# A change to a kernel

A Trainium2 kernel in Tile for eight cores. Each change is traced through the code before it is run; then its result is given, and at the end why.

## The inputs

From the reference program:

~~~python
D_MODEL = 1024
BATCH = 1
SEQ = 256
DEPTH = 2
GRID_W = 64
CTX_LEN = 256
EPS = 1e-6
HG_HEADS = 4
HG_DK = 128
HG_DV = 128
HG_WIDTH = HG_HEADS * HG_DV
HG_CHUNK = 64
MLA_HEADS = 8
MLA_NOPE = 64
MLA_ROPE = 32
MLA_V = 64
MLA_Q_RANK = 384
MLA_KV_RANK = 256
MLA_WIDTH = MLA_HEADS * MLA_V
MLA_SCALE = (MLA_NOPE + MLA_ROPE) ** -0.5
Q_BLOCK = 128
ROPE_THETA = 10000.0
N_EXPERTS = 16
N_GROUPS = 4
EXPERTS_PER_GROUP = N_EXPERTS // N_GROUPS
TOP_K = 2
D_EXPERT = 512
MOE_BLOCK = 128
IN_SPLITS = (HG_HEADS * HG_DK, HG_WIDTH, HG_HEADS * HG_DK, HG_HEADS * HG_DK, HG_WIDTH,
             MLA_Q_RANK, MLA_KV_RANK + MLA_ROPE, D_MODEL, D_MODEL)
IN_DIM = sum(IN_SPLITS)
kernel_name = 'hybrid_hgrn2_mla_grouped_moe_dit'
_drawn_inputs = setup_float32
def setup_float32(seed: int = 0) -> dict:
    key = jax.random.key(0)
    ks = jax.random.split(key, 25)
    nrm = lambda k, shape, scale: jax.random.normal(k, shape, jnp.float32) * scale
    gain = lambda k, shape: 1.0 + 0.1 * jax.random.normal(k, shape, jnp.float32)
    return {
        'x': nrm(ks[0], (BATCH, SEQ, D_MODEL), 1.0),
        'c': nrm(ks[1], (BATCH, D_MODEL), 1.0),
        'ctx': nrm(ks[2], (BATCH, CTX_LEN, D_MODEL), 1.0),
        'c_ctx': nrm(ks[3], (D_MODEL,), 1.0),
        'w_mod': nrm(ks[4], (DEPTH, D_MODEL, 6 * D_MODEL), 0.5 * D_MODEL ** -0.5),
        'b_mod': nrm(ks[5], (DEPTH, 6 * D_MODEL), 0.02),
        'norm1_g': gain(ks[6], (DEPTH, D_MODEL)),
        'norm2_g': gain(ks[7], (DEPTH, D_MODEL)),
        'w_in': nrm(ks[8], (DEPTH, D_MODEL, IN_DIM), D_MODEL ** -0.5),
        'gamma_fwd': nrm(ks[9], (DEPTH, HG_HEADS * HG_DK), 1.0),
        'gamma_bwd': nrm(ks[10], (DEPTH, HG_HEADS * HG_DK), 1.0),
        'hg_norm_g': gain(ks[11], (DEPTH, HG_WIDTH)),
        'q_norm_g': gain(ks[12], (DEPTH, MLA_Q_RANK)),
        'kv_norm_g': gain(ks[13], (DEPTH, MLA_KV_RANK)),
        'w_uq': nrm(ks[14], (DEPTH, MLA_Q_RANK, MLA_HEADS * (MLA_NOPE + MLA_ROPE)), MLA_Q_RANK ** -0.5),
        'w_ukv': nrm(ks[15], (DEPTH, MLA_KV_RANK, MLA_HEADS * (MLA_NOPE + MLA_V)), MLA_KV_RANK ** -0.5),
        'w_pa': nrm(ks[16], (DEPTH, HG_WIDTH, D_MODEL), HG_WIDTH ** -0.5),
        'w_pb': nrm(ks[17], (DEPTH, MLA_WIDTH, D_MODEL), MLA_WIDTH ** -0.5),
        'w_o': nrm(ks[18], (DEPTH, D_MODEL, D_MODEL), D_MODEL ** -0.5),
        'w_router': nrm(ks[19], (D_MODEL, N_EXPERTS), D_MODEL ** -0.5),
        'router_bias': nrm(ks[20], (N_EXPERTS,), 0.01),
        'w_gate_e': nrm(ks[21], (DEPTH, N_EXPERTS, D_MODEL, D_EXPERT), D_MODEL ** -0.5),
        'w_up_e': nrm(ks[22], (DEPTH, N_EXPERTS, D_MODEL, D_EXPERT), D_MODEL ** -0.5),
        'w_down_e': nrm(ks[23], (DEPTH, N_EXPERTS, D_EXPERT, D_MODEL), D_EXPERT ** -0.5),
        'final_g': gain(ks[24], (D_MODEL,)),
    }
def setup_float32(seed=0):
    import zlib
    import numpy as np
    out = dict(_drawn_inputs(seed))
    spreads = {}
    factors = {'q_norm_g': 8.0, 'kv_norm_g': 8.0, 'gamma_fwd': 3.076, 'gamma_bwd': 2.742}
    for name, (base, spread) in spreads.items():
        noise = np.random.default_rng([zlib.crc32(name.encode()), seed]).standard_normal(out[name].shape)
        drawn = base * np.exp(spread * noise) if base else spread * noise
        out[name] = jnp.asarray(drawn.astype(out[name].dtype))
    for name, factor in factors.items():
        out[name] = (out[name] * factor).astype(out[name].dtype)
    return out
def setup_inputs():
    return {k: jnp.asarray(v).astype(jnp.bfloat16) for k, v in setup_float32(0).items()}
~~~

## The kernel

This version passes the check below. Parts that the changes do not touch are left out, as marked.

~~~python
import numpy as np
import ml_dtypes
import concourse.bass as bass
from concourse import mybir
from concourse.kernels.custom_comms.mesh import tile_mesh_allgather_device, tile_mesh_alltoall_device
F32 = mybir.dt.float32
BF = mybir.dt.bfloat16
FH = mybir.dt.float16
U8 = mybir.dt.uint8
U32 = mybir.dt.uint32
A = mybir.AluOpType
AF = mybir.ActivationFunctionType
AX = mybir.AxisListType
RG = [list(range(8))]
ALL8 = ("core_a", "core_b", "hbm")
EPS = 1e-6
SCALE = 96 ** -0.5
C_Q, C_V, C_F, C_G, C_DQ, C_KV, C_PE, C_GA, C_GB, C_END = 0, 128, 256, 384, 512, 896, 1152, 1216, 1344, 1472
def input_shard_spec():
    e = (None, ALL8, None, None)
# ... lines 21 to 27 stand in the diff
        "w_up_e": e,
        "w_down_e": e,
    }
def _tables():
    bf = ml_dtypes.bfloat16
    ident = np.eye(128, dtype=np.float32)
    masks = np.zeros((128, 8, 128), np.uint8)
    s = np.arange(128)[:, None]
    t = np.arange(128)[None, :]
# ... lines 37 to 50 left out
    ropeq = np.concatenate([np.ones((64, 512), np.float32), cos, sin], 0)
    ropek = np.concatenate([cos, sin], 0)
    ksum = np.zeros((64, 128), np.float32)
    for i in range(32):
        for a in (0, 32):
            for b in (64, 96):
                ksum[a + i, b + i] = 1.0
    per = np.zeros((8, 128, 8), np.float32)
    for r in range(8):
        d = r % 2
        per[r, :, 0] = 1.0 - d
        per[r, :, 1] = d
# ... lines 63 to 72 stand in the diff
        self.tc, self.nc, self.ins, self.outs = tc, tc.nc, ins, outs
    def ps(self, shape, dt=F32):
        return self.psp.tile(shape, dt, tag="ps", name="ps")
    def sb(self, shape, dt, name, tag=None):
        b = name.split('#')[0]
        if b in WALIAS:
            return self.wp.tile(shape, dt, name=b, tag=WALIAS[b])
        return self.sbp.tile(shape, dt, name=b, tag=ALIAS.get(b, b))
    def wt(self, shape, dt, name):
        return self.wp.tile(shape, dt, name=name, tag=name)
    def run(self):
        tc, nc = self.tc, self.nc
        with tc.tile_pool(name="c", bufs=1) as self.cp, tc.tile_pool(name="w", bufs=1) as self.wp, \
# ... lines 86 to 110 stand in the diff
        p = c["per"]
        self.mf, self.mb, self.rm, self.hmf, self.hmb = (p[:, i:i + 1] for i in range(5))
        ones = self.cp.tile([128, 128], BF, name="ones")
        nc.vector.memset(ones[:], 1.0)
        self.ones = ones
        epst = self.cp.tile([128, 1], F32, name="epst")
        nc.vector.memset(epst[:], EPS)
        self.eps = epst
        zin = self.sb([64, 1024], BF, "zin")
# ... lines 120 to 122 left out
        rows = {}
        o = [0]
        def put(key, src, n):
            nc.scalar.dma_start(out=vr[o[0]:o[0] + n, :], in_=src)
            rows[key] = o[0]
            o[0] += n
        nc.vector.memset(vr[:], 0.0)
        put("c_ctx", ins["c_ctx"][:].rearrange("(t p) -> t p", p=128), 8)
        put("c", ins["c"][0].rearrange("(t p) -> t p", p=128), 8)
        put("n1", ins["norm1_g"][:].rearrange("l (t p) -> (l t) p", p=128), 16)
# ... lines 133 to 140 stand in the diff
            o[0] += 2
        rb = self.sb([32, 16], BF, "rb")
        self.rbt = self.cp.tile([64, 16], F32, name="rbt")
        vb = self.sb([96, 128], BF, "vb")
        nc.scalar.dma_start(out=vb[:], in_=ins["b_mod"][:].rearrange("l (t p) -> (l t) p", p=128))
        pt = self.ps([128, 512], BF)
        nc.tensor.transpose(pt[:, 0:128], vr[:], c["ident_b"][:])
        nc.tensor.transpose(pt[:, 128:224], vb[:], c["ident_b"][0:96, 0:96])
        vec = self.cp.tile([128, 224], F32, name="vec")
        nc.vector.tensor_copy(vec[:], pt[:, 0:224])
        self.vec = lambda key, i, n=1: vec[:, rows[key] + i:rows[key] + i + n]
# ... lines 152 to 159 left out
        iota = self.cp.tile([64, 16], F32, name="iota")
        nc.gpsimd.iota(iota[:], [[1, 16]], base=0, channel_multiplier=0, allow_small_or_imprecise_dtypes=True)
        self.iota = iota
        th = self.sb([128, 16], F32, "cth")
        nc.scalar.activation(th[:], vec[:, 0:16], AF.Tanh, scale=0.5)
        sc = self.sb([128, 16], F32, "csc")
        nc.vector.scalar_tensor_tensor(sc[:], th[:], 1.0, vec[:, 0:16], A.add, A.mult)
        scb = self.sb([128, 2, 16], FH, "scb")
# ... lines 168 to 200 stand in the diff
        for i, nm in enumerate(("gamma_fwd", "gamma_bwd")):
            nc.vector.tensor_tensor(d[:, i:i + 1], self.vec(nm, 1), self.vec(nm, 0), A.subtract)
        nc.vector.tensor_scalar(d[:, 0:1], d[:, 0:1], self.mf, None, A.mult)
        nc.vector.scalar_tensor_tensor(d[:, 2:3], d[:, 1:2], self.mb, d[:, 0:1], A.mult, A.add)
        nc.scalar.activation(d[:, 3:4], d[:, 2:3], AF.Tanh, scale=0.5)
        nc.vector.memset(lb[:, 0:2], 0.5)
        nc.vector.tensor_scalar(lb[:, 3:4], d[:, 3:4], -0.25, 0.25, A.mult, A.add)
        nc.vector.tensor_scalar(lb[:, 2:3], lb[:, 3:4], -1.0, 1.0, A.mult, A.add)
        nc.vector.tensor_scalar(lb[:, 4:8], lb[:, 0:4], -1.0, None, A.mult)
        nc.vector.tensor_scalar(lb[:, 4:5], lb[:, 4:5], 1.0, None, A.add)
        nc.vector.tensor_scalar(lb[:, 6:7], lb[:, 6:7], 1.0, None, A.add)
        self.lb = lb
        pz = self.ps([128, 8, 64], BF)
        for t in range(8):
            nc.tensor.transpose(pz[:, t, :], zin[:, 128 * t:128 * t + 128], c["ident_b"][0:64, 0:64])
# ... lines 216 to 229 stand in the diff
        n = ns * 32
        sq = self.sb([128, 8, n], BF, "nsq#%d" % n)
        nc.scalar.activation(sq[:].rearrange("p t (s c) -> p t s c", s=ns), z, AF.Square)
        pp = self.ps([128, n])
        for t in range(8):
            nc.tensor.matmul(pp[:], lhsT=self.ones[:], rhs=sq[:, t, :], start=t == 0, stop=t == 7)
        r = self.rstd(pp[:], [128, n], 1024, "nr#%d" % n)
        h = self.sb([128, 8, ns, 32], F32, "nh#%d" % n)
        rb = r[:].rearrange("p (o s c) -> p o s c", o=1, s=ns).to_broadcast([128, 8, ns, 32])
        nc.vector.tensor_tensor(h[:], z, rb, A.mult)
        hb = self.sb([128, 8, ns, 32], out_dt, name)
        if shift is None:
            nc.vector.tensor_tensor(hb[:], h[:], amul.unsqueeze(3).to_broadcast([128, 8, ns, 32]), A.mult)
        else:
            nc.vector.tensor_tensor(h[:], h[:], amul.unsqueeze(3).to_broadcast([128, 8, ns, 32]), A.mult)
            nc.vector.tensor_tensor(hb[:], h[:], shift.unsqueeze(3).to_broadcast([128, 8, ns, 32]), A.add)
        return hb
    def make_amul(self, l, key, m, segs, name):
        nc = self.nc
        a = self.sb([128, 8, len(segs)], F32, name)
        g = self.vec(key, 8 * l, 8)
# ... lines 251 to 275 stand in the diff
            nc.gpsimd.tensor_copy(dst[:, :, :, h], src[:, :, :, 1 - h])
# ... lines 277 to 330 stand in the diff
        ns = len(qsegs)
# ... lines 332 to 343 stand in the diff
            lo = None
            if g is None:
                nc.scalar.activation(hi[:], src, AF.Copy)
            else:
                nc.scalar.activation(hi[:], src, AF.Copy, scale=g)
            if hp:
                lo = self.sb(shape, FH, name + "l")
                if g is None:
                    nc.vector.tensor_tensor(lo[:], src, hi[:], A.subtract)
                else:
                    nc.vector.scalar_tensor_tensor(lo[:], src, g, hi[:], A.mult, A.subtract)
            return [hi, lo] if hp else [hi]
        def fl(ap):
            return ap.rearrange("p (s t) -> p s t", t=256)[:, :, ::-1]
        gsend = self.sb([128, 8, 2, ns, 32], F32, "gsend#%d" % ns)
        asend = self.sb([128, 8, 2, ns, 32], FH, "asend#%d" % ns)
        pf = proj(C_F, 128)
        t1 = self.sb([128, 512], F32, "t1")
        t2 = self.sb([128, 512], F32, "t2")
# ... lines 363 to 366 left out
        Kd = self.sb([128, 512], FH, "Kd")
# ... lines 368 to 378 left out
        vT = self.sb([128, 512], FH, "vT")
        flipsel(vT[:], pv[:], 512)
        Qd = self.sb([128, nq], FH, "Qd#%d" % nq)
# ... lines 382 to 384 left out
            nc.tensor.transpose(ptv[:, 128 * i:128 * i + 128], vT[:, 128 * i:128 * i + 128], self.c["ident_h"][:])
        Vt = self.sb([128, 4, 128], FH, "Vt")
# ... lines 387 to 396 left out
                nc.vector.tensor_tensor(att[:], pa[:], self.c["ident_b"][:].unsqueeze(1).to_broadcast([128, nch, 128]), A.mult)
# ... lines 398 to 400 left out
        tot = f[:]
        for li in range(1, 8):
# ... lines 403 to 413 left out
            tot = nt[:]
        ptk = self.ps([128, 512], FH)
        for i in range(3):
            nc.tensor.transpose(ptk[:, 128 * i:128 * i + 128], Kd[:, 128 * i:128 * i + 128], self.c["ident_h"][:])
# ... lines 418 to 422 left out
        S = self.sb([128, 3, 128], F32, "S")
# ... lines 424 to 427 left out
        nc.vector.tensor_copy(Sb[:], S[:])
        po = self.ps([128, nq])
        for j, ch in enumerate(qch):
            cs = slice(128 * j, 128 * j + 128)
            nc.tensor.matmul(po[:, cs], lhsT=Vt[:, ch, :], rhs=att[:, j, :], start=True, stop=ch == 0)
            if ch > 0:
                nc.tensor.matmul(po[:, cs], lhsT=Sb[:, ch - 1, :], rhs=Qd[:, cs], start=False, stop=True)
        tm = self.rp.tile([128, 512], FH, tag="ftmp", name="ftmp")
# ... lines 436 to 495 stand in the diff
            pz = self.ps([128, nk])
            nc.tensor.matmul(pz[:], lhsT=qT[:, 128 * j:128 * j + 128], rhs=kT[:, 0:nk], start=True, stop=True)
            st = self.rp.tile([128, 4], F32, tag="st", name="st")
            nc.vector.tensor_reduce(st[:, 0:1], pz[:], AX.X, A.max)
            nc.vector.tensor_scalar(st[:, 1:2], st[:, 0:1], -SCALE, None, A.mult)
            P = self.rp.tile([128, 512], F32, tag="P", name="P")
            nc.scalar.activation(P[:, 0:nk], pz[:], AF.Exp, bias=st[:, 1:2], scale=SCALE, accum_out=st[:, 2:3])
            nc.vector.reciprocal(st[:, 3:4], st[:, 2:3])
# ... lines 504 to 507 left out
                nc.tensor.transpose(pt[:, i, :], Pn[:, 128 * i:128 * i + 128], self.c["ident_f" if hp else "ident_h"][:])
# ... lines 509 to 513 left out
        msend = self.sb([128, 8, ns, 32], F32, "m_send#%d" % l)
# ... lines 515 to 517 left out
        pg = proj(C_G, 128, not last)
        for s in range(ns):
            nc.scalar.activation(asend[:, :, 1, s, :], pg[:, 256 * s:256 * s + 256].rearrange("p (S c) -> p S c", c=32),
                                 AF.Copy, scale=self.rm)
        for i, col in enumerate((C_GA, C_GB)):
            pg = proj(col, 128, not last, i == 1)
            for s in range(ns):
                nc.scalar.activation(gsend[:, :, i, s, :], pg[:, 256 * s:256 * s + 256].rearrange("p (S c) -> p S c", c=32),
# ... lines 526 to 540 stand in the diff
        nc.vector.tensor_tensor(og[:], av[:, :, 0, 0:2, :], av[:, :, 1, 0:2, :], A.add)
        mv = mrecv[:].rearrange("p (k e) c -> p k e c", e=2)
        nc.vector.tensor_tensor(mmf[:], mv[:, :, 0, :], mv[:, :, 1, :], A.add)
        mm = split(mmf[:], [128, 4, n], "mm")
        osq = self.sb([128, 4, n], BF, "osq#%d" % n)
        nc.scalar.activation(osq[:], og[:, :, 0, :], AF.Square)
        gt = self.sb([128, 4, n], F32, "gt#%d" % n)
        nc.scalar.activation(gt[:], og[:, :, 1, :], AF.Tanh, scale=0.5)
        pss = self.ps([128, 4 * n])
        nc.tensor.matmul(pss[:], lhsT=self.ones[:], rhs=osq[:].rearrange("p k c -> p (k c)"), start=True, stop=True)
        ro = self.rstd(pss[:], [128, 4 * n], 128, "ro#%d" % n)
        nc.vector.scalar_tensor_tensor(gt[:], gt[:], 1.0, og[:, :, 1, :], A.add, A.mult)
        hg = self.sb([128, 4], F32, "hgh")
        nc.vector.tensor_scalar(hg[:], self.vec("hg", 4 * l, 4), 0.5, None, A.mult)
        nc.vector.tensor_tensor(gt[:], gt[:], hg[:].unsqueeze(2).to_broadcast([128, 4, n]), A.mult)
        nc.vector.tensor_tensor(gt[:], gt[:], ro[:].rearrange("p (k c) -> p k c", k=4), A.mult)
        aa = self.sb([128, 4, n], FH, "aa#%d" % n)
        nc.vector.tensor_tensor(aa[:], gt[:], og[:, :, 0, :], A.mult)
        def small_mm(wt, nk, rhs):
            pp = self.ps([128, 8, n])
            for t in range(8):
                for j, rh in enumerate(rhs):
                    for k in range(nk):
# ... lines 564 to 569 stand in the diff
        mx2 = self.sb([128, 8, n], F32, "mxb#%d" % n)
        mxs = self.sb([128, 8, n], F32, "mxs#%d" % n)
        nc.vector.scalar_tensor_tensor(mx2[:], grecv[:, :, 1, :], 1.0, pB[:], A.add, A.mult)
        nc.vector.scalar_tensor_tensor(mx[:], grecv[:, :, 0, :], 1.0, pA[:], A.add, A.mult)
        nc.vector.tensor_tensor(mxs[:], mx[:], mx2[:], A.add)
        mxb = split(mxs[:], [128, 8, n], "mxc")
        pY = small_mm(wo, 8, mxb)
        zs = self.z[:, :, qsegs[0]:2, :]
        g2 = self.sb([128, 8, ns], F32, "g2#%d" % ns)
        nc.vector.tensor_scalar(g2[:], self.modv(l, 2, qsegs), 0.5, None, A.mult)
        zt = self.sb([128, 8, ns, 32], F32, "zt#%d" % ns)
        bc = lambda v: v.unsqueeze(3).to_broadcast([128, 8, ns, 32])
# ... lines 582 to 596 stand in the diff
            pc = self.ps([128, N])
            for r in range(8):
                nc.tensor.matmul(pc[:, n * r:n * r + n], lhsT=crecv[:, r, e:e + 1].to_broadcast([n, 128]),
                                 rhs=self.c["ident_f"][0:n, 0:n], start=True, stop=True)
            nc.vector.tensor_scalar(cb[:, e, :], pc[:], 0.5, None, A.mult)
        act = self.sb([128, 8, N], FH, "act#%d" % ns)
        for e in range(2):
            for ft in range(4):
                pp = []
# ... lines 606 to 611 left out
                tt = self.rp.tile([128, N], F32, tag="P", name="tt")
# ... lines 613 to 617 left out
        ysend = self.sb([128, 8, 8, n], FH, "ysend#%d" % ns)
        for t in range(8):
            py = self.ps([128, N])
            for k in range(8):
                nc.tensor.matmul(py[:], lhsT=dw[k // 4][:, k % 4, 128 * t:128 * t + 128], rhs=act[:, k, :],
                                 start=k == 0, stop=k == 7)
            dst = ysend[:, :, t, :]
            src = py[:].rearrange("p (S c) -> p S c", c=n)
            if t % 2:
                nc.scalar.activation(dst, src, AF.Copy)
# ... lines 628 to 641 stand in the diff
        hv = h2[:].rearrange("p t s c -> p t (s c)")
        for t in range(8):
            nc.tensor.matmul(pl[:], lhsT=hv[:, t, :], rhs=self.wrf[:, t, :], start=t == 0, stop=t == 7)
        sc = self.sb([n, 16], F32, "r_sc#%d" % n)
        nc.scalar.activation(sc[:], pl[:], AF.Tanh, scale=0.5)
        nc.vector.tensor_scalar(sc[:], sc[:], 0.5, 0.5, A.mult, A.add)
        sel = self.sb([n, 16], F32, "r_sel#%d" % n)
        nc.vector.tensor_tensor(sel[:], sc[:], self.rbt[0:n, :], A.add)
# ... lines 650 to 652 left out
        mn = t[:, 1, :].rearrange("p (g j) -> p g j", j=2)
# ... lines 654 to 686 left out
    def final(self):
        nc = self.nc
        a = self.vec("fin", 0, 8).unsqueeze(2)
        h = self.norm(self.z[:, :, 1:2, :], 1, a, None, BF, "hfin")
        pt = self.ps([32, 1024], BF)
        for t in range(8):
            nc.tensor.transpose(pt[:, 128 * t:128 * t + 128], h[:, t, 0, :], self.c["ident_b"][:])
# ... lines 694 to 700 stand in the diff
~~~

## The check

Each version is built for the chip and then run in the instruction-level simulator with its race detector on. The run must end, and the outputs must be finite and agree with the reference within bounds. A version can fail by a data race, a semaphore race, a deadlock, NaN or inf, wrong values, a read of memory that it has not written, or a refusal by the build. The simulator fills memory that was never written with NaN and refuses most reads of bytes that still belong to an earlier tile. Tile gives a tile its slot at its first write; tiles of one tag take their slots in the order in which the code first writes them, while other ready work may be reordered; a deadlock over slots is found when the kernel is built.

## Change 1, to the kernel above

~~~diff
--- before.py
+++ after.py
@@ -21,7 +21,6 @@
     return {
         "x": (None, ALL8, None),
         "ctx": (None, ALL8, None),
-        "w_mod": (None, None, ALL8),
         "w_uq": (None, None, ALL8),
         "w_ukv": (None, None, None),
         "w_gate_e": e,
@@ -63,10 +62,15 @@
         per[r, 64 * d:64 * d + 64, 2] = 1.0
         per[r, :, 3] = 0.5 * (1.0 - d)
         per[r, :, 4] = 0.5 * d
-    return dict(ident_f=ident, ident_b=ident.astype(bf), ident_h=ident.astype(np.float16), masks=masks, ropeq=ropeq.astype(np.float16),
-                ropek=ropek.astype(np.float16), ksum=ksum.astype(bf), per=per)
+    ropeown = np.zeros((8, 64, 64), np.float32)
+    for r in range(8):
+        ropeown[r, :, 0:32] = ropek[:, 32 * r:32 * r + 32]
+        ropeown[r, :, 32:64] = ropek[:, 256 + 32 * r:256 + 32 * r + 32]
+    return dict(ident_f=ident, ident_b=ident.astype(bf), ident_h=ident.astype(np.float16), masks=masks, ropeq=ropeq,
+                ropeown=ropeown, ksum=ksum.astype(bf), per=per)
+DBG = None
 ALIAS = {"og": "t1", "mxs": "t1", "mx": "t2", "mxb": "f", "zt": "kvsq", "nh": "rkv", "h2": "rq", "hA": "hT",
-         "fs": "zin", "cb": "gsend", "aa": "Kd", "mmf": "vT", "mmh": "kpeh", "mml": "kpel", "mxch": "dq0h", "mxcl": "dq0l", "mrecv": "dqs", "h1f": "kpf", "gt": "q", "ro": "Qd", "h2b": "Vt"}
+         "fs": "zin", "cb": "gsend", "aa": "Kd", "mmf": "vT", "h1f": "t1", "h1l": "t2", "gt": "q", "ro": "Qd", "h2b": "Vt"}
 WALIAS = {"act": "wpa", "ysend": "wpb", "yr": "wo"}
 class K:
     def __init__(self, tc, ins, outs):
@@ -86,25 +90,27 @@
                 tc.tile_pool(name="s", bufs=1) as self.sbp, tc.tile_pool(name="r", bufs=2) as self.rp, \
                 tc.tile_pool(name="p", bufs=8, space=bass.MemoryType.PSUM) as self.psp:
             self.setup()
+            self.load_attn(0, 0)
             for l in range(2):
                 self.layer(l)
             self.final()
     def setup(self):
         nc, ins = self.nc, self.ins
+        self.gate = None
         self.pid = nc.sync.partition_id()
         self.head = self.pid // 2
         self.dir = self.pid % 2
         T = _tables()
         c = {}
         for k, v in T.items():
-            if k == "per":
-                d = nc.inline_tensor(v, name="tab_per")
-                t = self.cp.tile([128, 8], F32, name="c_per")
+            if k in ("per", "ropeown"):
+                d = nc.inline_tensor(v, name="tab_" + k)
+                t = self.cp.tile(list(v.shape[1:]), F32, name="c_" + k)
                 nc.sync.dma_start(out=t[:], in_=d[bass.ds(self.pid, 1), :, :].rearrange("a p c -> p (a c)"))
             else:
                 d = nc.inline_tensor(v, name="tab_" + k)
-                t = self.cp.tile(list(v.shape), mybir.dt.from_np(v.dtype) if hasattr(mybir.dt, "from_np") else
-                                 {np.dtype(np.float32): F32, np.dtype(np.uint8): U8, np.dtype(np.float16): FH}.get(v.dtype, BF), name="c_" + k)
+                t = self.cp.tile(list(v.shape), {np.dtype(np.float32): F32, np.dtype(np.uint8): U8,
+                                                 np.dtype(np.float16): FH}.get(v.dtype, BF), name="c_" + k)
                 nc.scalar.dma_start(out=t[:], in_=d[:])
             c[k] = t
         self.c = c
@@ -133,8 +139,10 @@
         put("n2", ins["norm2_g"][:].rearrange("l (t p) -> (l t) p", p=128), 16)
         put("fin", ins["final_g"][:].rearrange("(t p) -> t p", p=128), 8)
         put("hg", ins["hg_norm_g"][:].rearrange("l (t p) -> (l t) p", p=128), 8)
-        put("qn", ins["q_norm_g"][:].rearrange("l (t p) -> (l t) p", p=128), 6)
-        put("kvn", ins["kv_norm_g"][:].rearrange("l (t p) -> (l t) p", p=128), 4)
+        rows["mn"] = o[0]
+        for l in range(2):
+            put("qn", ins["q_norm_g"][l].rearrange("(t p) -> t p", p=128), 3)
+            put("kvn", ins["kv_norm_g"][l].rearrange("(t p) -> t p", p=128), 2)
         for nm in ("gamma_fwd", "gamma_bwd"):
             nc.sync.dma_start(out=vr[o[0]:o[0] + 2, :], in_=ins[nm][:, bass.ds(self.head * 128, 128)])
             rows[nm] = o[0]
@@ -168,33 +176,10 @@
         nc.vector.tensor_scalar(scb[:, 0, :], sc[:], 0.5, None, A.mult)
         nc.vector.scalar_tensor_tensor(scb[:, 1, :], sc[:], 0.5, scb[:, 0, :], A.mult, A.subtract)
         scb = scb[:].rearrange("p h (s t) -> p h s t", s=2)
-        pm = self.ps([128, 2, 6, 4])
-        for l in range(2):
-            wm = []
-            for hf in range(2):
-                t = self.wp.tile([128, 4, 768], BF, name="wm", tag=("wpa", "wpb", "wd0", "wd1")[2 * l + hf])
-                nc.sync.dma_start(out=t[:], in_=ins["w_mod"][l, 512 * hf:512 * hf + 512].rearrange("(t p) c -> p t c", p=128))
-                wm.append(t)
-            for i in range(6):
-                for k in range(8):
-                    nc.tensor.matmul(pm[:, l, i, :], lhsT=wm[k // 4][:, k % 4, 128 * i:128 * i + 128], rhs=scb[:, :, :, k],
-                                     start=k == 0, stop=k == 7)
-        msend = self.sb([128, 24], F32, "msend")
-        mlo = self.sb([128, 24], F32, "mlo")
-        mv = msend[:].rearrange("p (a s) -> p a s", s=2)
-        pmv = pm[:].rearrange("p l i (h s) -> p (l i) h s", h=2)
-        nc.vector.tensor_copy(mlo[:].rearrange("p (a s) -> p a s", s=2), pmv[:, :, 1, :])
-        nc.vector.tensor_tensor(mv, pmv[:, :, 0, :], mlo[:].rearrange("p (a s) -> p a s", s=2), A.add)
-        mall = self.sb([128, 8, 24], F32, "mall")
-        tile_mesh_allgather_device(self.tc, mall[:], msend[:], "R p f -> S p R f", replica_groups=RG)
-        self.mod = []
-        mv = mall[:].rearrange("p r (l i s) -> p l s r i", l=2, i=6)
-        for l in range(2):
-            m = self.cp.tile([128, 2, 48], F32, name=f"mod{l}")
-            for s in range(2):
-                nc.vector.tensor_tensor(m[:, s, :].rearrange("p (r i) -> p r i", i=6), mv[:, l, s],
-                                        vec[:, 128 + 48 * l:128 + 48 * l + 48].rearrange("p (r i) -> p r i", i=6), A.add)
-            self.mod.append(m)
+        self.scb = scb
+        self.mod = [self.cp.tile([128, 2, 48], F32, name=f"mod{l}") for l in range(2)]
+        self.modbias = lambda l, i, n: vec[:, 128 + 48 * l + i:128 + 48 * l + i + n]
+        self.mod_part("a", [(0, 0, 2)])
         self.lbA, self.lbB, self.lbA1, self.lbB1 = [], [], [], []
         lb = self.cp.tile([128, 8], F32, name="lb")
         d = self.sb([128, 4], F32, "lbd")
@@ -216,14 +201,67 @@
         z = self.cp.tile([128, 8, 2, 32], F32, name="z")
         nc.vector.tensor_copy(z[:].rearrange("p t s c -> p (t s c)"), pz[:].rearrange("p t c -> p (t c)"))
         self.z = z
+    def mod_part(self, tag, parts):
+        nc, ins = self.nc, self.ins
+        tot = sum(n for _, _, n in parts)
+        pm = self.ps([128, tot, 4])
+        j = 0
+        for pi, (l, g0, n) in enumerate(parts):
+            wm = self.wp.tile([128, 8, 128 * n], BF, name="wm", tag={"a": ("wd0",), "b": ("wd1", "wg1", "wu1")}[tag][pi])
+            self.dma(out=wm[:], in_=ins["w_mod"][l, :, bass.ds(self.pid * (128 * n) + g0 * 128, 128 * n)].rearrange("(t p) c -> p t c", p=128))
+            for i in range(n):
+                for k in range(8):
+                    nc.tensor.matmul(pm[:, j, :], lhsT=wm[:, k, 128 * i:128 * i + 128], rhs=self.scb[:, :, :, k],
+                                     start=k == 0, stop=k == 7)
+                j += 1
+        msend = self.sb([128, tot, 2], F32, "ms" + tag)
+        mlo = self.sb([128, tot, 2], F32, "mlo" + tag)
+        nc.vector.tensor_copy(mlo[:], pm[:, :, 2:4])
+        last = nc.vector.tensor_tensor(msend[:], pm[:, :, 0:2], mlo[:], A.add)
+        mall = self.sb([128, 8, tot, 2], F32, "mall" + tag)
+        self.xchg([("ag", mall[:].rearrange("p r i s -> p r (i s)"), msend[:].rearrange("p i s -> p (i s)"))])
+        j = 0
+        for l, g0, n in parts:
+            for s in range(2):
+                nc.vector.tensor_tensor(self.mod[l][:, s, g0:g0 + 8 * n].rearrange("p (r i) -> p r i", i=n),
+                                        mall[:, :, j:j + n, s],
+                                        self.modbias(l, g0, 8 * n).rearrange("p (r i) -> p r i", i=n), A.add)
+            j += n
+        return last
+    def dma(self, out, in_):
+        i = self.nc.sync.dma_start(out=out, in_=in_)
+        if self.gate is not None:
+            self.tc.add_manual_dep(i.ins, self.gate.ins.name,
+                                   mybir.DependencyInfo(mybir.DependencyClass.Sync, mybir.DependencyReason.DATA), reason="gate")
+        return i
+    def xchg(self, ops):
+        with self.tc.collective(replica_groups=RG, shared_outs=[o for _, o, _ in ops], sems=1) as cc:
+            (recv,) = cc.sems
+            tot = 0
+            for kind, o, i in ops:
+                if kind == "ag":
+                    tot += cc.remote_dma_broadcast_einops(o, i, remote_sem=recv, repeat="R p f -> S p R f")
+                else:
+                    tot += cc.remote_dma_broadcast_einops(o, i, remote_sem=recv, rearrange="R p S f -> S p R f")
+            cc.wait_inc(recv, tot, acquire=[o for _, o, _ in ops])
     def modv(self, l, m, segs):
         v = self.mod[l][:].rearrange("p s (m d) -> p m d s", d=8)[:, m]
         return v[:, :, segs[0]:segs[-1] + 1]
+    def rsqrt(self, r, x, nm):
+        nc = self.nc
+        I32 = mybir.dt.int32
+        nc.vector.tensor_scalar(r.bitcast(I32), x.bitcast(I32), -0.5, 1597463007.0, A.mult, A.add)
+        t = self.rp.tile([128, 512], F32, tag="nwt", name="nwt")[0:r.shape[0], 0:r.shape[1]]
+        for _ in range(3):
+            nc.vector.tensor_tensor(t, r, r, A.mult)
+            nc.vector.scalar_tensor_tensor(t, t, -0.5, x, A.mult, A.mult)
+            nc.vector.scalar_tensor_tensor(r, t, 1.5, r, A.add, A.mult)
     def rstd(self, psum_ap, shape, n, name):
         nc = self.nc
         r = self.sb(shape, F32, name)
-        nc.scalar.activation(r[:], psum_ap, AF.Sqrt, scale=1.0 / n, bias=self.eps[0:shape[0], :])
-        nc.vector.reciprocal(r[:], r[:])
+        x = self.sb(shape, F32, name + "x")
+        nc.vector.tensor_scalar(x[:], psum_ap, 1.0 / n, EPS, A.mult, A.add)
+        self.rsqrt(r[:], x[:], name)
         return r
     def norm(self, z, ns, amul, shift, out_dt, name):
         nc = self.nc
@@ -251,25 +289,33 @@
         nc.vector.scalar_tensor_tensor(a[:], self.modv(l, m, segs), 1.0,
                                        g.unsqueeze(2).to_broadcast([128, 8, len(segs)]), A.add, A.mult)
         return a
-    def load_attn(self, l):
+    def dump(self, name, ap, shape, dt):
+        if DBG is None: return
+        d = DBG(name, shape, dt)
+        self.nc.sync.dma_start(out=d[:], in_=ap)
+    def load_attn(self, l, part):
         nc, ins = self.nc, self.ins
-        w = self.wt([128, 8, C_END], BF, "win")
         W = ins["w_in"]
+        if part == 0:
+            self.w = self.wt([128, 8, C_END], BF, "win")
+        w = self.w
         def ld(dst, off, n):
-            nc.sync.dma_start(out=w[:, :, dst:dst + n], in_=W[l, :, bass.ds(off, n)].rearrange("(t p) c -> p t c", p=128))
-        ld(C_F, self.dir * 512 + self.head * 128 + 1024, 128)
+            self.dma(out=w[:, :, dst:dst + n], in_=W[l, :, bass.ds(off, n)].rearrange("(t p) c -> p t c", p=128))
+        if part == 0:
+            ld(C_DQ, 2560, 672)
+            ld(C_F, self.dir * 512 + self.head * 128 + 1024, 128)
+            src = w[:, :, C_PE:C_PE + 32].rearrange("p t (a h j) -> p t a h j", a=2, h=2)
+            dst = w[:, :, C_PE + 32:C_PE + 64].rearrange("p t (a h j) -> p t a h j", a=2, h=2)
+            for h in range(2):
+                nc.gpsimd.tensor_copy(dst[:, :, :, h], src[:, :, :, 1 - h])
+            return
         ld(C_Q, self.head * 128, 128)
         ld(C_V, self.head * 128 + 512, 128)
-        ld(C_DQ, 2560, 672)
         ld(C_G, self.head * 128 + 2048, 128)
         ld(C_GA, self.pid * 128 + 3232, 128)
         ld(C_GB, self.pid * 128 + 4256, 128)
-        src = w[:, :, C_PE:C_PE + 32].rearrange("p t (a h j) -> p t a h j", a=2, h=2)
-        dst = w[:, :, C_PE + 32:C_PE + 64].rearrange("p t (a h j) -> p t a h j", a=2, h=2)
-        for h in range(2):
-            nc.gpsimd.tensor_copy(dst[:, :, :, h], src[:, :, :, 1 - h])
         uq = self.wt([128, 3, 128], BF, "uq")
-        nc.sync.dma_start(out=uq[:, :, 0:96], in_=ins["w_uq"][l].rearrange("(t p) c -> p t c", p=128))
+        self.dma(out=uq[:, :, 0:96], in_=ins["w_uq"][l].rearrange("(t p) c -> p t c", p=128))
         src = uq[:, :, 64:96].rearrange("p t (a h j) -> p t a h j", a=2, h=2)
         dst = uq[:, :, 96:128].rearrange("p t (a h j) -> p t a h j", a=2, h=2)
         for h in range(2):
@@ -277,54 +323,94 @@
         uk = self.wt([128, 2, 128], BF, "uk")
         uv = self.wt([128, 2, 2, 128], BF, "uv")
         nc.gpsimd.memset(uk[:, :, 64:128], 0.0)
-        nc.sync.dma_start(out=uv[:].rearrange("p t h c -> p t (h c)"),
-                          in_=ins["w_ukv"][l, :, bass.ds(self.head * 256, 256)].rearrange("(t p) c -> p t c", p=128))
-        nc.sync.dma_start(out=uk[:, :, 0:64], in_=ins["w_ukv"][l, :, bass.ds(self.pid * 128, 64)].rearrange("(t p) c -> p t c", p=128))
-        return w, uq, uk, uv
+        self.dma(out=uv[:].rearrange("p t h c -> p t (h c)"),
+                 in_=ins["w_ukv"][l, :, bass.ds(self.head * 256, 256)].rearrange("(t p) c -> p t c", p=128))
+        self.dma(out=uk[:, :, 0:64], in_=ins["w_ukv"][l, :, bass.ds(self.pid * 128, 64)].rearrange("(t p) c -> p t c", p=128))
+        self.uq, self.uk, self.uv = uq, uk, uv
     def load_merge(self, l):
-        nc, ins = self.nc, self.ins
-        wpa = self.wt([128, 4, 1024], BF, "wpa")
-        wpb = self.wt([128, 4, 1024], BF, "wpb")
-        wo = self.wt([128, 8, 1024], BF, "wo")
-        nc.sync.dma_start(out=wpa[:], in_=ins["w_pa"][l].rearrange("(t p) c -> p t c", p=128))
-        nc.sync.dma_start(out=wpb[:], in_=ins["w_pb"][l].rearrange("(t p) c -> p t c", p=128))
+        ins = self.ins
+        self.wpa = self.wt([128, 4, 1024], BF, "wpa")
+        self.wpb = self.wt([128, 4, 1024], BF, "wpb")
+        self.wo = self.wt([128, 8, 1024], BF, "wo")
+        self.dma(out=self.wpb[:], in_=ins["w_pb"][l].rearrange("(t p) c -> p t c", p=128))
+        self.dma(out=self.wpa[:], in_=ins["w_pa"][l].rearrange("(t p) c -> p t c", p=128))
         for h in range(2):
-            nc.sync.dma_start(out=wo[:, 4 * h:4 * h + 4, :], in_=ins["w_o"][l, 512 * h:512 * h + 512].rearrange("(t p) c -> p t c", p=128))
-        return wpa, wpb, wo
-    def load_moe(self, l):
-        nc, ins = self.nc, self.ins
-        g, u, d = [], [], []
-        for e in range(2):
-            wg = self.wt([128, 8, 512], BF, f"wg{e}")
-            wu = self.wt([128, 8, 512], BF, f"wu{e}")
-            nc.sync.dma_start(out=wg[:], in_=ins["w_gate_e"][l, e].rearrange("(t p) c -> p t c", p=128))
-            nc.sync.dma_start(out=wu[:], in_=ins["w_up_e"][l, e].rearrange("(t p) c -> p t c", p=128))
-            g.append(wg)
-            u.append(wu)
+            self.dma(out=self.wo[:, 4 * h:4 * h + 4, :], in_=ins["w_o"][l, 512 * h:512 * h + 512].rearrange("(t p) c -> p t c", p=128))
+    def load_gu(self, l, e):
+        ins = self.ins
+        if e == 0:
+            self.gw, self.uw, self.dw = [], [], []
+        wg = self.wt([128, 8, 512], BF, f"wg{e}")
+        wu = self.wt([128, 8, 512], BF, f"wu{e}")
+        self.dma(out=wg[:], in_=ins["w_gate_e"][l, e].rearrange("(t p) c -> p t c", p=128))
+        self.dma(out=wu[:], in_=ins["w_up_e"][l, e].rearrange("(t p) c -> p t c", p=128))
+        self.gw.append(wg)
+        self.uw.append(wu)
+    def load_d(self, l):
         for e in range(2):
             wd = self.wt([128, 4, 1024], BF, f"wd{e}")
-            nc.sync.dma_start(out=wd[:], in_=ins["w_down_e"][l, e].rearrange("(t p) c -> p t c", p=128))
-            d.append(wd)
-        return g, u, d
+            self.dma(out=wd[:], in_=self.ins["w_down_e"][l, e].rearrange("(t p) c -> p t c", p=128))
+            self.dw.append(wd)
     def layer(self, l):
         nc, tc = self.nc, self.tc
         last = l == 1
-        w, uq, uk, uv = self.load_attn(l)
+        self.dump('zi%d'%l, self.z[:], [128,8,2,32], F32)
+        hp = l == 0
         a1 = self.make_amul(l, "n1", 1, (0, 1), "a1")
         h1f = self.norm(self.z[:], 2, a1[:], self.modv(l, 0, (0, 1)), F32, "h1f")[:].rearrange("p t s c -> p (t s c)")
         h1 = self.sb([128, 512], FH, "h1")
-        nc.scalar.activation(h1[:], h1f, AF.Copy)
+        self.gate = nc.scalar.activation(h1[:], h1f, AF.Copy)
         hT = self.sb([128, 8, 512], FH, "hT")
-        tile_mesh_allgather_device(tc, hT[:], h1[:], "R p f -> S p R f", replica_groups=RG)
+        self.xchg([("ag", hT[:], h1[:])])
+        self.load_attn(l, 1)
+        w, uq, uk, uv = self.w, self.uq, self.uk, self.uv
         hv = hT[:].rearrange("p r (t s c) -> p t s r c", t=8, s=2)
-        hvl = None
-        hp = l == 0
+        nhl = 2 if hp else 1
+        hl = [h1]
         if hp:
             h1l = self.sb([128, 512], FH, "h1l")
             nc.vector.tensor_tensor(h1l[:], h1f, h1[:], A.subtract)
-            hTl = self.wp.tile([128, 8, 512], FH, name="hTl", tag="wo")
-            tile_mesh_allgather_device(tc, hTl[:], h1l[:], "R p f -> S p R f", replica_groups=RG)
-            hvl = hTl[:].rearrange("p r (t s c) -> p t s r c", t=8, s=2)
+            hl.append(h1l)
+        pd = self.ps([128, 6, 64])
+        for j in range(6):
+            m = 64 if j == 5 else 128
+            for i, hh in enumerate(hl):
+                for k in range(8):
+                    nc.tensor.matmul(pd[0:m, j, :], lhsT=w[:, k, C_DQ + 128 * j:C_DQ + 128 * j + m],
+                                     rhs=hh[:, 64 * k:64 * k + 64], start=i + k == 0, stop=i == nhl - 1 and k == 7)
+        lsq = self.sb([128, 5, 64], FH, "lsq")
+        nc.scalar.activation(lsq[:], pd[:, 0:5, :], AF.Square, scale=1.0 / 16)
+        pss = self.ps([128, 2, 64])
+        for j in range(5):
+            i = j // 3
+            nc.tensor.matmul(pss[:, i, :], lhsT=self.ones[:], rhs=lsq[:, j, :], start=j in (0, 3), stop=j in (2, 4))
+        lx = self.sb([128, 128], F32, "lx")
+        lr = self.sb([128, 128], F32, "lr")
+        nc.vector.tensor_scalar(lx[:, 0:64], pss[:, 0, :], 256.0 / 384, EPS, A.mult, A.add)
+        nc.vector.tensor_scalar(lx[:, 64:128], pss[:, 1, :], 1.0, EPS, A.mult, A.add)
+        self.rsqrt(lr[:], lx[:], "lr")
+        ln = self.sb([128, 5, 64], F32, "ln")
+        nc.vector.tensor_tensor(ln[:, 0:3, :], pd[:, 0:3, :], lr[:, 0:64].unsqueeze(1).to_broadcast([128, 3, 64]), A.mult)
+        nc.vector.tensor_tensor(ln[:, 3:5, :], pd[:, 3:5, :], lr[:, 64:128].unsqueeze(1).to_broadcast([128, 2, 64]), A.mult)
+        nc.vector.tensor_tensor(ln[:], ln[:], self.vec("mn", 5 * l, 5).unsqueeze(2).to_broadcast([128, 5, 64]), A.mult)
+        lpe = self.sb([64, 64], F32, "lpe")
+        nc.vector.tensor_tensor(lpe[:], pd[0:64, 5, :], self.c["ropeown"][:], A.mult)
+        ml = self.sb([128, nhl, 6, 64], FH, "ml%d" % l)
+        nc.gpsimd.memset(ml[64:128, :, 5, :], 0.0)
+        nc.scalar.activation(ml[:, 0, 0:5, :], ln[:], AF.Copy)
+        g = nc.scalar.activation(ml[0:64, 0, 5, :], lpe[:], AF.Copy)
+        if hp:
+            nc.vector.tensor_tensor(ml[:, 1, 0:5, :], ln[:], ml[:, 0, 0:5, :], A.subtract)
+            g = nc.vector.tensor_tensor(ml[0:64, 1, 5, :], lpe[:], ml[0:64, 0, 5, :], A.subtract)
+        mT = self.wp.tile([128, 8, nhl, 6, 64], FH, name="mT", tag="wo")
+        self.xchg([("ag", mT[:].rearrange("p r h j c -> p r (h j c)"), ml[:].rearrange("p h j c -> p (h j c)"))])
+        mv = mT[:].rearrange("p r h j (s c) -> p h j s r c", s=2)
+        self.gate = g
+        if l == 0:
+            self.mod_part("b", [(0, 16, 4), (1, 0, 2), (1, 16, 4)])
+        self.load_merge(l)
+        if l == 0:
+            self.load_gu(l, 0)
         q0 = 256 if last else 0
         nq = 512 - q0
         qsegs = (1,) if last else (0, 1)
@@ -332,12 +418,9 @@
         def proj(col, m, full=True, prec=False):
             n = 512 if full else nq
             pp = self.ps([m, n])
-            hs = [hv, hvl] if prec and hp else [hv]
-            for i, v in enumerate(hs):
-                for k in range(8):
-                    rhs = v[:, k] if n == 512 else v[:, k, 1]
-                    nc.tensor.matmul(pp[:], lhsT=w[:, k, col:col + m], rhs=rhs, start=i + k == 0,
-                                     stop=k == 7 and i == len(hs) - 1)
+            for k in range(8):
+                rhs = hv[:, k] if n == 512 else hv[:, k, 1]
+                nc.tensor.matmul(pp[:], lhsT=w[:, k, col:col + m], rhs=rhs, start=k == 0, stop=k == 7)
             return pp
         def split(src, shape, name, g=None):
             hi = self.sb(shape, FH, name + "h")
@@ -436,60 +519,40 @@
         nc.scalar.activation(tm[:, 0:nq].rearrange("p (s t) -> p s t", t=256), fl(po[:]), AF.Copy, scale=self.mb)
         for s in range(ns):
             cs = slice(256 * s, 256 * s + 256)
-            nc.vector.scalar_tensor_tensor(asend[:, :, 0, s, :], po[:, cs].rearrange("p (S c) -> p S c", c=32), self.mf,
+            asend_last = nc.vector.scalar_tensor_tensor(asend[:, :, 0, s, :], po[:, cs].rearrange("p (S c) -> p S c", c=32), self.mf,
                                            tm[:, cs].rearrange("p (S c) -> p S c", c=32), A.mult, A.add)
         SD = F32 if hp else FH
-        kvsq = self.sb([128, 2, 512], BF, "kvsq")
-        pkv = [proj(C_KV + 128 * i, 128, True, True) for i in range(2)]
+        np_ = nhl
+        def mview(h, j, rows=128, q=False):
+            v = mv[0:rows, h, j]
+            return v[:, 1] if q and last else v
+        pk = self.ps([128, 512])
+        for h in range(nhl):
+            nc.tensor.matmul(pk[:], lhsT=self.c["ksum"][:], rhs=mview(h, 5, 64), start=h == 0, stop=False)
         for i in range(2):
-            nc.scalar.activation(kvsq[:, i, :], pkv[i][:], AF.Square)
-        pss = self.ps([128, 512])
-        for i in range(2):
-            nc.tensor.matmul(pss[:], lhsT=self.ones[:], rhs=kvsq[:, i, :], start=i == 0, stop=i == 1)
-        rkv = self.rstd(pss[:], [128, 512], 256, "rkv")
-        kvn = []
-        for i in range(2):
-            kf = self.rp.tile([128, 512], F32, tag="P", name="kf")
-            nc.vector.tensor_tensor(kf[:], pkv[i][:], rkv[:], A.mult)
-            kvn.append(split(kf[:], [128, 512], "kvn%d" % i, self.vec("kvn", 2 * l + i)))
-        np_ = len(kvn[0])
-        ppe = proj(C_PE, 64, True, True)
-        kpf = self.sb([64, 512], F32, "kpf")
-        nc.vector.tensor_tensor(kpf[:], ppe[:], self.c["ropek"][:], A.mult)
-        kpe = split(kpf[:], [64, 512], "kpe")
-        pk = self.ps([128, 512])
-        for j, t in enumerate(kpe):
-            nc.tensor.matmul(pk[:], lhsT=self.c["ksum"][:], rhs=t[:], start=j == 0, stop=False)
-        for i in range(2):
-            for j in range(np_):
-                nc.tensor.matmul(pk[:], lhsT=uk[:, i, :], rhs=kvn[i][j][:], start=False, stop=i == 1 and j == np_ - 1)
+            for h in range(nhl):
+                nc.tensor.matmul(pk[:], lhsT=uk[:, i, :], rhs=mview(h, 3 + i), start=False, stop=i == 1 and h == nhl - 1)
         kT = self.sb([128, 512], SD, "kT")
         nc.scalar.activation(kT[:], pk[:], AF.Copy)
+        kvc = self.sb([128, nhl, 2, 512], FH, "kvc")
+        for h in range(nhl):
+            for i in range(2):
+                nc.gpsimd.tensor_copy(kvc[:, h, i].rearrange("p (s r c) -> p s r c", s=2, c=32), mv[:, h, 3 + i])
         pvv = self.ps([128, 4, 128])
         for j in range(4):
             for i in range(2):
-                for h in range(np_):
-                    nc.tensor.matmul(pvv[:, j, :].rearrange("p (h c) -> p h c", h=2), lhsT=kvn[i][h][:, 128 * j:128 * j + 128],
-                                     rhs=uv[:, i, :, 64:128], start=i + h == 0, stop=i == 1 and h == np_ - 1)
+                for h in range(nhl):
+                    lh = kvc[:, h, i, 128 * j:128 * j + 128]
+                    nc.tensor.matmul(pvv[:, j, :].rearrange("p (h c) -> p h c", h=2), lhsT=lh,
+                                     rhs=uv[:, i, :, 64:128], start=i + h == 0, stop=i == 1 and h == nhl - 1)
         V2 = self.sb([128, 4, 128], SD, "V2")
         nc.scalar.activation(V2[:], pvv[:], AF.Copy)
-        dqs = self.sb([128, 3, nq], BF, "dqs#%d" % nq)
-        dq = []
-        for i in range(3):
-            pd = proj(C_DQ + 128 * i, 128, not last, True)
-            dq.append(split(pd[:], [128, nq], "dq%d" % i, self.vec("qn", 3 * l + i)))
-            nc.scalar.activation(dqs[:, i, :], pd[:], AF.Square)
-        pss = self.ps([128, nq])
-        for i in range(3):
-            nc.tensor.matmul(pss[:], lhsT=self.ones[:], rhs=dqs[:, i, :], start=i == 0, stop=i == 2)
-        rq = self.rstd(pss[:], [128, nq], 384, "rq#%d" % nq)
-        nc.vector.tensor_tensor(rq[:], rq[:], self.c["ropeq"][:, q0:512], A.mult)
         pqq = self.ps([128, nq])
         for i in range(3):
-            for j in range(np_):
-                nc.tensor.matmul(pqq[:], lhsT=uq[:, i, :], rhs=dq[i][j][:], start=i + j == 0, stop=i == 2 and j == np_ - 1)
+            for h in range(nhl):
+                nc.tensor.matmul(pqq[:], lhsT=uq[:, i, :], rhs=mview(h, i, 128, True), start=i + h == 0, stop=i == 2 and h == nhl - 1)
         qT = self.sb([128, nq], SD, "qT#%d" % nq)
-        nc.vector.tensor_tensor(qT[:], pqq[:], rq[:], A.mult)
+        nc.vector.tensor_tensor(qT[:], pqq[:], self.c["ropeq"][:, q0:512], A.mult)
         pm = self.ps([128, nq])
         for j in range(nq // 128):
             nk = 512 if last or j >= 2 else 256
@@ -526,15 +589,15 @@
                                      AF.Tanh, scale=0.5)
         n = 32 * ns
         grecv = self.sb([128, 8, 2, n], F32, "grecv#%d" % ns)
-        tile_mesh_alltoall_device(tc, grecv[:].rearrange("p r w c -> p r (w c)"),
-                                  gsend[:].rearrange("p r w s c -> p r (w s c)"), replica_groups=RG)
+        self.xchg([("a2a", grecv[:].rearrange("p r w c -> p r (w c)"), gsend[:].rearrange("p r w s c -> p r (w s c)"))])
         arecv = self.sb([128, 8, 2, n], FH, "arecv#%d" % ns)
-        tile_mesh_alltoall_device(tc, arecv[:].rearrange("p r w c -> p r (w c)"),
-                                  asend[:].rearrange("p r w s c -> p r (w s c)"), replica_groups=RG)
         mrecv = self.sb([128, 8, n], F32, "mrecv#%d" % ns)
-        tile_mesh_alltoall_device(tc, mrecv[:], msend[:].rearrange("p r s c -> p r (s c)"), replica_groups=RG)
-        wpa, wpb, wo = self.load_merge(l)
-        gw, uw, dw = self.load_moe(l)
+        self.xchg([("a2a", arecv[:].rearrange("p r w c -> p r (w c)"), asend[:].rearrange("p r w s c -> p r (w s c)")),
+                   ("a2a", mrecv[:], msend[:].rearrange("p r s c -> p r (s c)"))])
+        self.gate = asend_last
+        wpa, wpb, wo = self.wpa, self.wpb, self.wo
+        if l == 1:
+            self.load_gu(l, 0)
         av = arecv[:].rearrange("p (k e) w c -> p k e w c", e=2)
         og = self.sb([128, 4, 2, n], F32, "og#%d" % n)
         mmf = self.sb([128, 4, n], F32, "mmf#%d" % n)
@@ -564,6 +627,8 @@
                         nc.tensor.matmul(pp[:, t, :], lhsT=wt[:, k, 128 * t:128 * t + 128], rhs=rh[:, k, :],
                                          start=k + j == 0, stop=k == nk - 1 and j == len(rhs) - 1)
             return pp
+        self.dump('mm%d'%l, mmf[:], [128,4,n], F32)
+        self.dump('aa%d'%l, aa[:], [128,4,n], FH)
         pB = small_mm(wpb, 4, mm)
         pA = small_mm(wpa, 4, [aa])
         mx = self.sb([128, 8, n], F32, "mx#%d" % n)
@@ -582,15 +647,22 @@
         v4 = lambda pp: pp[:].rearrange("p t (s c) -> p t s c", s=ns)
         nc.vector.tensor_tensor(zt[:], v4(pY), bc(g2[:]), A.mult)
         nc.vector.tensor_tensor(zs, zs, zt[:], A.add)
+        self.dump('zm%d'%l, self.z[:], [128,8,2,32], F32)
         a2 = self.make_amul(l, "n2", 4, qsegs, "a2#%d" % ns)
         h2 = self.norm(zs, ns, a2[:], self.modv(l, 3, qsegs), F32, "h2#%d" % ns)
         h2b = self.sb([128, 8 * n], FH, "h2b#%d" % ns)
-        nc.scalar.activation(h2b[:], h2[:].rearrange("p t s c -> p (t s c)"), AF.Copy)
+        self.gate = nc.scalar.activation(h2b[:], h2[:].rearrange("p t s c -> p (t s c)"), AF.Copy)
         hA = self.sb([128, 8, 8, n], FH, "hA#%d" % ns)
-        tile_mesh_allgather_device(tc, hA[:].rearrange("p r t c -> p r (t c)"), h2b[:], "R p f -> S p R f", replica_groups=RG)
+        self.xchg([("ag", hA[:].rearrange("p r t c -> p r (t c)"), h2b[:])])
+        self.load_gu(l, 1)
+        self.load_d(l)
+        gw, uw, dw = self.gw, self.uw, self.dw
+        if l == 0:
+            self.load_attn(1, 0)
         csend = self.route(h2, n, ns)
+        self.dump('comb%d'%l, csend[:], [n,16], F32)
         crecv = self.sb([n, 8, 2], F32, "crecv#%d" % ns)
-        tile_mesh_alltoall_device(tc, crecv[:], csend[:].rearrange("p (S e) -> p S e", e=2), replica_groups=RG)
+        self.xchg([("a2a", crecv[:], csend[:].rearrange("p (S e) -> p S e", e=2))])
         N = 8 * n
         cb = self.sb([128, 2, N], F32, "cb#%d" % ns)
         for e in range(2):
@@ -628,14 +700,16 @@
             else:
                 nc.vector.tensor_copy(dst, src)
         yr = self.sb([128, 8, 8 * n], FH, "yr#%d" % ns)
-        tile_mesh_alltoall_device(tc, yr[:], ysend[:].rearrange("p S t c -> p S (t c)"), replica_groups=RG)
+        self.xchg([("a2a", yr[:], ysend[:].rearrange("p S t c -> p S (t c)"))])
         pF = self.ps([128, 8, n])
         for r in range(8):
             nc.tensor.matmul(pF[:].rearrange("p t c -> p (t c)"), lhsT=self.c["ident_b"][:], rhs=yr[:, r, :],
                              start=r == 0, stop=r == 7)
         zt = self.sb([128, 8, ns, 32], F32, "zt#%d" % ns)
+        self.dump('moe%d'%l, None, None, None) if 0 else None
         nc.vector.tensor_tensor(zt[:], v4(pF), bc(self.modv(l, 5, qsegs)), A.mult)
         nc.vector.tensor_tensor(zs, zs, zt[:], A.add)
+    def _x(self): pass
     def route(self, h2, n, ns):
         nc = self.nc
         pl = self.ps([n, 16])
@@ -694,7 +768,7 @@
         fs = self.sb([32, 1024], BF, "fs")
         nc.vector.tensor_copy(fs[:], pt[:])
         fr = self.wp.tile([32, 8, 1024], BF, name="fr", tag="wo")
-        tile_mesh_allgather_device(self.tc, fr[:], fs[:], "R p f -> S p R f", replica_groups=RG)
+        self.xchg([("ag", fr[:], fs[:])])
         nc.sync.dma_start(out=self.outs[0][0].rearrange("(r t) d -> t r d", t=32), in_=fr[:])
 def kernel(tc, ins, outs):
     K(tc, ins, outs).run()
~~~

### Trace

1. Hunks in order.
- The input spec drops `w_mod`.
- Tables: `ropeq` becomes float32, `ropek` goes, and `ropeown` (8,64,64) arrives.
- ALIAS: `h1f` goes to tag `t1` and `h1l` to `t2`; the split aliases go.
- `run` calls `load_attn(0, 0)` early.
- Vector rows: `qn` and `kvn` merge into `mn`.
- `mod_part` replaces the whole modulation block (tags `wd0`, `wd1`, `wg1`, `wu1`).
- `dma` adds a gate edge, and `xchg` replaces the mesh helpers with one semaphore per collective.
- `rsqrt` and `rstd` replace Sqrt and reciprocal, adding the tile `name + "x"` and the ring tile `nwt`.
- `load_attn`, `load_merge`, `load_gu` and `load_d` are split up.
- `layer` computes latents locally and gathers `mT` in tag `wo`.
- `proj` loses its low half.
- The attention operands come from `mv` and `kvc`.
- The all-to-alls of `arecv` and `mrecv` are merged, the dumps are inert (`DBG = None`), and the final gather uses `xchg`.

2. Table and row edits. `ropeown` is cut per core by `d[bass.ds(self.pid, 1), :, :]` into a tile of shape [64,64], which matches `list(v.shape[1:])`. The old rows were 6 `qn` + 4 `kvn` = 10; the new ones are 2 × (3+2) = 10, so the later rows keep their offsets. `self.vec("mn", 5 * l, 5)` reads rows 0..4 for l=0 and 5..9 for l=1, in the order q,q,q,kv,kv, which is the order of `ln`.

3. Modulation. Part "a" is `(0, 0, 2)`: `wm` is 8 × 256 × 2 = 4096 bytes in `wd0`. Core r takes columns from r·256, and the output goes to `mod[0]` columns 0..15, which are m=0 and m=1. Part "b" has n = 4, 2, 4: 10 × 4 × 4 = 160 PSUM bytes, and `wm` is at most 8 KiB, the size of its tag. It fills columns 16..47 of mod0 and both ranges of mod1. Are any columns read before they are written? The first norm of layer 0 takes `modv(l, 0, ...)` and `make_amul(..., 1, ...)`, columns 0..15, which part "a" wrote. The uses of m=2..5 come after "b". The sum `pm[:, :, 0:2]` with `mlo` takes only one PSUM tensor, as the Trainium skill's PSUM page requires on VectorE.

4. The new normaliser. Lines of `rstd`:
`r = self.sb(shape, F32, name)` and `x = self.sb(shape, F32, name + "x")`.
`sb` begins with `b = name.split('#')[0]` and gives `self.sbp.tile(shape, dt, name=b, tag=ALIAS.get(b, b))`. Does the suffix give `x` a tag of its own?
The caller in `norm` is `self.rstd(pp[:], [128, n], 1024, "nr#%d" % n)`. In layer 0, ns=2 and n=64, so `name` is `"nr#64"`. Then `name + "x"` is `"nr#64x"`, and splitting at '#' leaves `"nr"`. The "x" stands after the '#' and is thrown away. `nr` is in neither WALIAS nor ALIAS, so both tiles take tag `nr`.

5. How many slots has the tag? The pool line ends `tc.tile_pool(name="s", bufs=1) as self.sbp`: one. So `r` and `x` must hold the same single slot in turn.

6. First writes, in code order for the first norm:
(a) `nc.vector.tensor_scalar(x[:], psum_ap, 1.0 / n, EPS, A.mult, A.add)` writes `x`, which takes the slot, since slots are given at the first write and not at the `tile()` call.
(b) `nc.vector.tensor_scalar(r.bitcast(I32), x.bitcast(I32), ...)` is the first write of `r` and reads `x`.
(c) Three trips of Newton: each has `scalar_tensor_tensor(t, t, -0.5, x, ...)`, reading `x`, then `scalar_tensor_tensor(r, t, 1.5, r, ...)`, writing `r`.
The release of `x` depends on all its accessors: (a), (b) and the middle line of each trip. (b) cannot be placed until `r` has a slot; the slot is free only after `x` is released; `x` is released only after (b) and the third trip, which themselves need `r`. That is a closed cycle: (b) waits for itself. No reordering helps, because (b) reads `x` and writes `r` in one instruction.

7. Could `r` take the slot first, by being created first? No: creation gives nothing, and in any case (b) would still need both tiles live. Could the two be seen as one tile? They come from two `tile()` calls. The second caller, `"ro#%d" % n`, has the same shape: `ro` and its `x` both go through ALIAS to `Qd`, again one slot. The direct use in `layer` escapes: `lx` and `lr` have plain, different names, and `nwt` lies in the ring pool with bufs=2.

8. The integer step: x's bits as a number, times -0.5, plus 1597463007, in fp32. The VectorE page says integers are converted and exact only below 2^24; the rounding error is tiny beside the seed's own error, and three Newton steps absorb it. So the arithmetic would be sound if the slots were.

9. Remaining places, briefly. `mT` is 8 × 2 × 6 × 64 × 2 = 12288 bytes in `wo`, within its 16 KiB. `load_merge` writes `wo` in code before the readers of `mT`; those readers (`pk`, `kvc`, `pqq`) use `uk` and `uq`, loaded earlier on the same queue, so no cycle shows there. `pd` is 6 × 64 × 4 = 1536 bytes in one bank; its groups run one after another, so each `start` clears bits only of finished groups. Group j=5 writes partitions 0..63, and `lpe` reads `pd[0:64, 5, :]`. `ml[64:128, :, 5, :]` is zeroed, so the gather sends no unwritten bytes. In part 0 of `load_attn`, `ld(C_DQ, 2560, 672)` fills columns 512..1183, covering the C_PE source 1152..1183 before the copies. `h1f` in `t1` and `h1l` in `t2` are read before the later `t1` and `t2` are first written.

10. What does the builder's collective do with `sems=1` and two operations? Its code is not printed, so nothing is rested on it.

11. Weighing. The one certain fault is in steps 4 to 6, met in the first norm of layer 0 on every schedule: two live tiles on a one-slot tag. Nothing printed refuses the trace earlier, and a slot cycle is found when the kernel is built. The forecast is a deadlock over the slot of tag `nr`.

Verdict before the run: it deadlocks (chance of passing: 3 in 100).

### Result

The version deadlocked.

~~~text
concourse.bass_interp.DeadlockException: Deadlock detected!
Tile uk_1603 (needed by I-1605, InstMemset from kernel.py::325) is waiting for a slot of tag 'uk' (without tag= or offset=, a tile's tag is its name) of pool 'w' (bufs=1); all of that tag's slots are held by uk_283.
Tile hgh_1986 (needed by I-1987, InstTensorScalarPtr from kernel.py::617) is waiting for a slot of tag 'hgh' (without tag= or offset=, a tile's tag is its name) of pool 's' (bufs=1); all of that tag's slots are held by hgh_896.
Tile nr_248 (needed by I-251, InstTensorScalarPtr from kernel.py::253) is waiting for a slot of tag 'nr' (without tag= or offset=, a tile's tag is its name) of pool 's' (bufs=1); all of that tag's slots are held by nr_249.
If the tiles on a line above must be live at the same time, raise bufs= for their tag or give some of them another tag.
Core 0, ins I-253, InstTensorTensor from kernel.py::256 deadlocked waiting for instruction I-251, InstTensorScalarPtr from kernel.py::253 to complete in instruction I-253
Core 0, ins I-254, InstTensorScalarPtr from kernel.py::257 deadlocked waiting for instruction I-253, InstTensorTensor from kernel.py::256 to complete in instruction I-254
Core 0, ins I-255, InstTensorScalarPtr from kernel.py::258 deadlocked waiting for instruction I-254, InstTensorScalarPtr from kernel.py::257 to complete in instruction I-255
Core 0, ins I-255, InstTensorScalarPtr from kernel.py::258 deadlocked waiting for instruction I-251, InstTensorScalarPtr from kernel.py::253 to complete in instruction I-255
Core 0, ins I-255, InstTensorScalarPtr from kernel.py::258 deadlocked waiting for instruction I-253, InstTensorTensor from kernel.py::256 to complete in instruction I-255
Core 0, ins I-256, InstTensorTensor from kernel.py::256 deadlocked waiting for instruction I-254, InstTensorScalarPtr from kernel.py::257 to complete in instruction I-256
[cut]
~~~

## Trying a fix

Steps 4 to 6 found this fault: `nr_248` is `r`, first written by I-251, and `nr_249` is `x`, holding the only `nr` slot; I-253 to I-256 are Newton steps behind them. The message is cut. `x` needs another slot, also for `ro`; the ring tag `nwt` adds no space.

~~~diff
--- before.py
+++ after.py
@@ -260,5 +260,5 @@
         nc = self.nc
         r = self.sb(shape, F32, name)
-        x = self.sb(shape, F32, name + "x")
+        x = self.rp.tile(shape, F32, tag="nwt", name="nwx")
         nc.vector.tensor_scalar(x[:], psum_ap, 1.0 / n, EPS, A.mult, A.add)
         self.rsqrt(r[:], x[:], name)
~~~

`x` and the Newton tile `t` now take the two `nwt` slots, at most 2 KiB each as before, while `r` keeps `nr` or `Qd`; the next pair waits only for finished work. Both callers of `rstd` are cured. No pool grows. The risk is a second fault behind the first: the new collectives, the gates, the integer seed or the accuracy of the rewritten latents, none of which ran before. Chance of passing: 66 in 100.

The patched version passed the check.

The pass confirms that the lost suffix was the only fault that the check meets in this change; nothing was run on a chip. The patch cures the slot cycle for both callers of `rstd` and undoes nothing of the change. `x` and `t` fill both `nwt` slots, so the next pair waits for their release. A name with the suffix before the `#` would also keep `x` off the slot of `r`, at the price of new tags.

## Why change 1 failed

The rule that decides the case comes from the code and the statement of the check: a tile takes its slot at its first write and keeps it until its last access, so one instruction that reads one tile and first writes another cannot have both on a tag with `bufs=1`. Before the change `rstd` had one tile: the Sqrt wrote `r` from PSUM and the reciprocal worked in place on it.

On a chip. The build stops while the instructions are being ordered, so no program exists and nothing reaches a chip.

The trace in hindsight. The forecast of a deadlock over tag `nr` was right, and steps 4 to 6 decided it. Step 7 rightly found the second instance, `"ro#%d" % n`, whose two tiles meet on `Qd`; the same patched line removes it. The message's lines for `uk` and `hgh` show later tiles waiting for earlier tiles of the same tags, whose uses cannot finish while the first normaliser is stopped; the patch leaves both tags alone and the version passed, so neither is a fault of its own.

Recounts hold: 4096 bytes for `wm` in part "a", 160 and 1536 bytes in PSUM, 12288 bytes for `mT`.

Step 10 rested nothing on code that is not printed. The patched version's pass bears out, for the simulator, the integer seed of step 8 and the `wo` order of step 9.

To carry over. When a helper derives a second tile's name by appending to its caller's, run the name through the tag function with the caller's real string: a suffix after the separator that the function cuts at puts both live tiles on one tag, which with `bufs=1` is one slot.
